# A change to a kernel

A Trainium2 kernel in raw Bass. Each change is traced through the code before it is run; then its result is given, and at the end why.

## The inputs

From the reference program:

~~~python
D_MODEL = 2048
BATCH = 1
SEQ = 256
DEPTH = 2
N_EVEN = (DEPTH + 1) // 2
N_ODD = DEPTH // 2
EPS = 1e-6
DA_WIDTH = D_MODEL // 2
DA_HEADS = 8
DA_HEAD_DIM = DA_WIDTH // DA_HEADS // 2
DA_V_DIM = 2 * DA_HEAD_DIM
ROPE_DIM = DA_HEAD_DIM // 4
ROPE_THETA = 500000.0
Q_BLOCK = 128
RW_WIDTH = D_MODEL // 2
RW_HEAD = 64
RW_HEADS = RW_WIDTH // RW_HEAD
DECAY_LORA = 64
AAA_LORA = 64
GATE_LORA = 32
RW_IN = 3 * RW_WIDTH + DECAY_LORA + AAA_LORA + GATE_LORA
RW_GN_EPS = 64e-5
EVEN_IN = 3 * DA_WIDTH + RW_IN
EVEN_OUT = DA_WIDTH + RW_WIDTH
HG_EXPAND = 128
HG_HEADS = D_MODEL // HG_EXPAND
HG_HEAD_DIM = D_MODEL // HG_HEADS
HG_CHUNK = 64
ODD_IN = 4 * D_MODEL
FFN_HIDDEN = -(-8 * D_MODEL // (3 * 256)) * 256
kernel_name = "hybrid_diffattn_rwkv7_hgrn2_swiglu"
_drawn_inputs = setup_inputs
def setup_inputs(seed: int = 0) -> dict:
    key = jax.random.key(seed)
    ks = iter(list(jax.random.split(key, 32)))
    nrm = lambda shape, scale: jax.random.normal(next(ks), shape, jnp.float32) * scale
    gain = lambda shape: 1.0 + nrm(shape, 0.02)
    D = D_MODEL
    return {
        "x": nrm((BATCH, SEQ, D), 1.0),
        "attn_norm_g": gain((DEPTH, D)),
        "ffn_norm_g": gain((DEPTH, D)),
        "final_norm_g": gain((D,)),
        "even_w_in": nrm((N_EVEN, D, EVEN_IN), D ** -0.5),
        "even_w_out": nrm((N_EVEN, EVEN_OUT, D), EVEN_OUT ** -0.5),
        "da_lambda": nrm((N_EVEN, 4, DA_HEAD_DIM), 0.1),
        "da_subln_g": gain((N_EVEN, DA_V_DIM)),
        "rw_mu": jax.random.uniform(next(ks), (N_EVEN, RW_IN), jnp.float32),
        "rw_w0": jax.random.uniform(next(ks), (N_EVEN, RW_WIDTH), jnp.float32, minval=-6.5, maxval=-1.5),
        "rw_w_up": nrm((N_EVEN, DECAY_LORA, RW_WIDTH), 0.1 * DECAY_LORA ** -0.5),
        "rw_a0": nrm((N_EVEN, RW_WIDTH), 0.1),
        "rw_a_up": nrm((N_EVEN, AAA_LORA, RW_WIDTH), 0.5 * AAA_LORA ** -0.5),
        "rw_g_up": nrm((N_EVEN, GATE_LORA, RW_WIDTH), GATE_LORA ** -0.5),
        "rw_k_k": 0.85 + nrm((N_EVEN, RW_WIDTH), 0.02),
        "rw_k_a": gain((N_EVEN, RW_WIDTH)),
        "rw_r_k": nrm((N_EVEN, RW_HEADS, RW_HEAD), 0.1),
        "rw_ln_w": gain((N_EVEN, RW_WIDTH)),
        "rw_ln_b": nrm((N_EVEN, RW_WIDTH), 0.01),
        "odd_w_in": nrm((N_ODD, D, ODD_IN), D ** -0.5),
        "odd_w_out": nrm((N_ODD, D, D), D ** -0.5),
        "hg_lower_bound": nrm((DEPTH, D), 1.0),
        "hg_norm_g": gain((N_ODD, HG_HEAD_DIM)),
        "ffn_w_gate": nrm((DEPTH, D, FFN_HIDDEN), D ** -0.5),
        "ffn_w_up": nrm((DEPTH, D, FFN_HIDDEN), D ** -0.5),
        "ffn_w_down": nrm((DEPTH, FFN_HIDDEN, D), FFN_HIDDEN ** -0.5),
    }
def setup_inputs(seed=0):
    import zlib
    import numpy as np
    out = dict(_drawn_inputs(seed))
    spreads = {}
    factors = {'ffn_norm_g': 2.744,
     'final_norm_g': 2.94,
     'da_subln_g': 3.776,
     'rw_w_up': 8.0,
     'rw_a0': 2.874,
     'rw_k_k': 7.378,
     'rw_k_a': 5.749,
     'rw_ln_w': 6.233,
     'rw_ln_b': 8.0,
     'hg_norm_g': 7.559}
    for name, (base, spread) in spreads.items():
        noise = np.random.default_rng([zlib.crc32(name.encode()), seed]).standard_normal(out[name].shape)
        drawn = base * np.exp(spread * noise) if base else spread * noise
        out[name] = __import__('jax').numpy.asarray(drawn.astype(out[name].dtype))
    for name, factor in factors.items():
        out[name] = (out[name] * factor).astype(out[name].dtype)
    return out
~~~

## The kernel

This version passes the check below. Parts that the changes do not touch are left out, as marked.

~~~python
from contextlib import ExitStack
import math
import numpy as np
import concourse.bass as bass
from concourse import mybir
F32 = mybir.dt.float32
F32R = mybir.dt.float32r
ACT = mybir.ActivationFunctionType
ALU = mybir.AluOpType
AX = mybir.AxisListType
P = 128
D = 2048
T = 256
KT = D // P
NRW = 8
NHG = 16
FB = 44
PASSES = (16, 16, 12)
# ... lines 19 to 24 left out
NEG_EXP_HALF = -math.exp(-0.5)
LOG_SHIFT = 24
C_ONES, C_HEAD, C_ROT = 0, 128, 256
# ... lines 28 to 35 left out
P_MU, P_W0, P_A0, P_KK, P_KA, P_RK = 0, 3, 4, 5, 6, 7
NPAR = 8
G_ATT0, G_FFN0, G_ATT1, G_FFN1, G_FIN = 0, 16, 32, 48, 64
# ... lines 39 to 41 left out
NG = G_LAM + 256
# ... lines 43 to 65 left out
        for half in range(2):
# ... lines 67 to 69 left out
    low = np.where(i[None, :] <= i[:, None], 0.0, -1e30)
# ... lines 71 to 73 left out
def build(nc, xT, w_even, w_even_out, w_odd, w_odd_out, w_gu, w_down, consts, gains, par, par_ln, wa_up, g_up, out):
    with ExitStack() as ctx:
        def sb(name, shape, dt=F32):
            return ctx.enter_context(nc.sbuf_tensor(name, shape, dt))
# ... lines 78 to 82 left out
        hs = sb("h_split", [P, KT, 2, T], F32R)
        ms = sb("mix_split", [P, KT, 2, T], F32R)
        hh, hl = hs[:, :, 0], hs[:, :, 1]
        mh, ml = ms[:, :, 0], ms[:, :, 1]
# ... lines 87 to 95 stand in the diff
            ap = arena[:, used[0]:used[0] + n]
            used[0] += n
            assert used[0] <= ARENA, used[0]
            if len(shape) == 2:
                ap = ap.rearrange("p (a b) -> p a b", b=shape[1])
            if len(shape) == 3:
                ap = ap.rearrange("p (a b c) -> p a b c", b=shape[1], c=shape[2])
            return ap
# ... lines 104 to 107 left out
        r3 = take(3, T + 1)
        d3 = take(3, T)
        xm = take(3, T)
        lw = take(T)
        ag = take(T)
        b_sum = take(2, P + 1)
# ... lines 114 to 130 left out
        rn = take(T)
        yT = take(T)
        otmp = take(T)
        thw = take(T)
        sgl = take(T)
        wa = take(P)
        gu = take(P)
        pj = take(NPAR)
        pln = take(2)
        aqk = take(2, T)
        av = take(T)
# ... lines 142 to 145 left out
        wt = take(3 * P)
# ... lines 147 to 153 stand in the diff
        gs = take(T)
# ... lines 155 to 161 left out
        In = take(2, P)
# ... lines 163 to 178 stand in the diff
        rot = cst[:, C_ROT:C_ROT + P]
        def level_mask(l):
            return cst[:, C_LVL + l * P:C_LVL + (l + 1) * P]
# ... lines 182 to 184 left out
        omka = small[:, 12:13]
# ... lines 186 to 208 left out
        evac_done = sem("product_evacuated")
# ... lines 210 to 221 stand in the diff
            "at_rot at_sin at_cos at_qk at_s at_sm at_mx at_nb at_p at_rc at_w0 at_w at_wT at_wt at_vT at_vn at_o at_ss at_ln",
            "at_rs at_on at_oT at_out at_hi at_end",
# ... lines 224 to 228 left out
        def waits(eng, count, *names):
            for name in names:
                eng.wait_ge(S[name], count)
# ... lines 232 to 237 left out
            def load(self, sp, src):
                sp.wait_ge(low_done, 2 * self.n + 2)
                sp.dma_start(raw[:, self.raw, 0:self.kt], src).then_inc(landed[self.raw], 16)
            def high(self, act, half):
                ks = slice(half * HALF, half * HALF + HALF)
                act.wait_ge(landed[self.raw], self.loads * 16)
                act.wait_ge(half_done, 2 * self.n + half + 1)
                act.activation(wh[:, self.res, ks], raw[:, self.raw, ks], ACT.Copy).then_inc(high_done, 1)
            def low(self, dve, half):
                ks = slice(half * HALF, half * HALF + HALF)
                dve.wait_ge(high_done, 2 * self.n + half + 1)
                dve.tensor_tensor(wl[:, self.res, ks], raw[:, self.raw, ks],
                                  wh[:, self.res, ks].bitcast(F32), ALU.subtract).then_inc(low_done, 1)
            def tile(self, pe, k, split, incs=(1, 1)):
                if k % HALF == 0:
                    pe.wait_ge(low_done, 2 * self.n + k // HALF + 1 + 2 * RAW)
                if k == 0:
                    pe.wait_ge(evac_done, self.n + 1)
                stop = k == self.kt - 1
                pe.matmul(acc[self.acc][:, 0:2 * T], wh[:, self.res, k], flat(split[:, k]), start=k == 0, stop=stop)
                last = pe.matmul(acc[self.acc][:, 0:T], wl[:, self.res, k], split[:, k, 0], start=False, stop=stop,
                                 skip_group_check=True)
                if k % HALF == HALF - 1 or k == self.kt - 1:
                    if incs[k // HALF]:
                        last.then_inc(half_done, incs[k // HALF])
# ... lines 263 to 278 left out
            def products(self, pe, half, split):
                self.run(pe, range(half * HALF, min(self.kt, half * HALF + HALF)), split)
# ... lines 281 to 286 left out
            def wait_evacuated(self, eng):
                eng.wait_ge(evac_done, self.n + 1 + 2)
        LOWRANK = 0
        EVEN = 2
        EVEN_OUT = EVEN + 6 * NRW
        FFN = []
        n = EVEN_OUT + KT
        for layer in range(2):
# ... lines 295 to 299 left out
            if layer == 0:
                ODD = n
                ODD_OUT = ODD + 4 * NHG
                n = ODD_OUT + KT
        TOTAL = n
        def even_block(j, i=None):
            return lambda u: Block(EVEN + 6 * j + 6 + u, i, 12)
        def evacuated(eng, n):
            eng.wait_ge(evac_done, n + 1 + 2)
# ... lines 309 to 318 stand in the diff
                    Block(EVEN + 6 + u, i, 12).load(sp, w_even[EVEN + 6 + u + 12 * i])
            for n in range(EVEN + 42, EVEN + 48):
                Block(n).load(sp, w_even[n])
            def square(base, w):
                with sp.Fori(0, KT // 4) as i:
                    for u in range(4):
                        Block(base + u, i, 4).load(sp, w[u + 4 * i])
            def ffn(layer):
                first = 0
                for m, (gate_up, down) in zip(PASSES, FFN[layer]):
                    with sp.Fori(0, m // 2) as i:
                        for u in range(4):
                            Block(gate_up + u, i, 4).load(sp, w_gu[layer][2 * first + u + 4 * i])
                    with sp.Fori(0, KT // 4) as i:
                        for u in range(4):
                            Block(down + u, i, 4, kt=m).load(sp, w_down[layer][u + 4 * i][:, first:first + m])
                    first += m
            square(EVEN_OUT, w_even_out)
            ffn(0)
            with sp.Fori(0, NHG) as i:
                for u in range(4):
                    Block(ODD + u, i, 4).load(sp, w_odd[u + 4 * i])
# ... lines 341 to 368 stand in the diff
                act.wait_ge(S["sq_total"], m + 1)
# ... lines 370 to 396 stand in the diff
            act.activation(sgl[0:32], xm[0:32, 1], ACT.Sigmoid).then_inc(S["low_acts"], 1)
# ... lines 398 to 400 left out
            def even_step(j, block, more=True):
                def high(half):
                    if half < 4 or more:
                        block(half // 2).high(act, half % 2)
# ... lines 405 to 492 left out
            even_step(0, even_block(0))
            with act.Fori(0, 3) as i:
# ... lines 495 to 512 stand in the diff
                    with act.Fori(0, m // 2) as i:
# ... lines 514 to 527 stand in the diff
                act.activation(gsig, hg, ACT.Sigmoid).then_inc(S["hg_sig"], 1)
            def odd_step(h, last=False):
# ... lines 530 to 556 left out
                act.activation(aln, ass, ACT.Ln, scale=1.0 / P, bias=c_eps).then_inc(S["hg_ln"], 1)
                act.wait_ge(S["hg_ln"], h + 1)
# ... lines 559 to 605 stand in the diff
            dve.tensor_tensor(sq_all[:, 0:4], sq_all[:, 0:4], sq_all[:, 4:8], ALU.add).then_inc(S["sq_sum"], 4)
            dve.wait_ge(S["sq_sum"], 12)
# ... lines 608 to 614 stand in the diff
            dve.wait_ge(S["lam_dve"], 2)
            dve.reduce_sum(lamt[:, 0:2], lamv, AX.X).then_inc(S["lam_dve"], 1)
            dve.wait_ge(S["lam_act"], 1)
            dve.tensor_tensor(lamt[:, 0:1], lamt[:, 3:4], lamt[:, 2:3], ALU.subtract).then_inc(S["lam_dve"], 1)
# ... lines 619 to 642 stand in the diff
                        block(half // 2).low(dve, half % 2)
                def evacuate(u):
                    if not more and u >= 0:
                        return
                    if 0 <= u < 3:
                        dve.wait_ge(S["rw_xv"], j + 1)
                    elif u in (3, 4):
# ... lines 650 to 669 stand in the diff
                mid = b_sum[:, :, P // 2]
                dve.tensor_scalar(nbm, mid, -1.0, None, ALU.mult).then_inc(S["rw_mid"], 1)
                dve.tensor_scalar(pbm, mid, 1.0, None, ALU.mult).then_inc(S["rw_mid"], 1)
# ... lines 673 to 683 stand in the diff
                dve.wait_ge(S["rw_e2"], 2 * j + 2)
                dve.tensor_tensor(bk[:, 1], d3[:, 0], flat(e2), ALU.mult).then_inc(S["rw_kt"], 1)
# ... lines 686 to 702 stand in the diff
                dve.tensor_tensor(scl, ebm, e1[:, 0, P:P + 1], ALU.mult).then_inc(S["rw_scl"], 1)
                dve.wait_ge(S["at_rot"], j + 1)
                dve.tensor_tensor(aro, bank(3).rearrange("p (a b) -> p a b", a=2), bc(cst[:, C_SIN:C_SIN + T], 2), ALU.mult).then_inc(S["at_sin"], 1)
# ... lines 706 to 774 left out
                dve.tensor_tensor(ml[:, j], atmp, mh[:, j].bitcast(F32), ALU.subtract).then_inc(S["at_end"], 1)
# ... lines 776 to 788 left out
                dve.tensor_tensor(rkb, bank(0)[:, 0:T], xm[:, 2], ALU.mult).then_inc(S["rw_bv"], 1)
# ... lines 790 to 800 left out
                dve.tensor_scalar(mh[:, NRW + j], otmp, 1.0, None, ALU.mult).then_inc(S["rw_hi"], 1)
                dve.wait_ge(S["rw_hi"], j + 1)
# ... lines 803 to 808 stand in the diff
                Block(EVEN + u + 2).low(dve, 1)
            even_step(0, even_block(0))
            with dve.Fori(0, 3) as i:
                for e in range(2):
# ... lines 813 to 819 stand in the diff
                    a, b = this.result(dve)
                    dve.tensor_tensor(x[:, k], x[:, k], a, ALU.add).then_inc(half_added, 1)
                    dve.wait_ge(half_added, k + 1 + first)
# ... lines 823 to 836 stand in the diff
                        one(4 * i + u, u, Block(base + u, i, 4, kt=kt), Block(base + 2 + u, i, 4))
# ... lines 838 to 844 stand in the diff
                        for b in range(2):
# ... lines 846 to 849 left out
                            Block(gate_up + 2 * b + 2, i, 4).low(dve, 1)
# ... lines 851 to 857 stand in the diff
                            dve.wait_ge(S["hid_high"], n + 1)
# ... lines 859 to 874 stand in the diff
                        Block(ODD + 4 + half // 2, h, 4).low(dve, half % 2)
# ... lines 876 to 904 left out
                waits(dve, h + 1, "hg_k")
                if not last:
# ... lines 907 to 913 stand in the diff
# ... lines 914 to 949 left out
                dve.tensor_tensor(ml[:, h], htmp, mh[:, h].bitcast(F32), ALU.subtract).then_inc(S["hg_end"], 1)
# ... lines 951 to 959 left out
# ... lines 960 to 984 stand in the diff
                    Block(n).products(pe, half, hs)
            def even_step(j, block, more=True):
                done = [0]
# ... lines 988 to 993 left out
                if not isinstance(j, int) or j > 0:
                    pe.wait_ge(S["rw_bv"], j)
                pe.wait_ge(S["at_end"], j + 1)
                pe.wait_ge(S["low_acts"], 3)
# ... lines 998 to 1004 stand in the diff
                pe.matmul(bank(2)[:, 0:T], head_ones, d3[:, 2], start=True, stop=True).then_inc(S["rw_ss"], 1)
                pe.wait_ge(S["rw_xv"], j + 1)
# ... lines 1007 to 1056 left out
                dense(4)
# ... lines 1058 to 1063 stand in the diff
                txt(2)
# ... lines 1065 to 1134 left out
                pe.matmul(bank(1)[:, 0:T], gu[0:32], sgl[0:32], start=True, stop=True).then_inc(S["rw_g"], 1)
                dense(KT * 6 - done[0])
                pe.wait_ge(S["rw_yn"], j + 1)
# ... lines 1138 to 1143 stand in the diff
                    even_step(1 + 2 * i + e, even_block(1 + e, i))
# ... lines 1145 to 1155 left out
            def ffn(layer):
                norm(1 + 2 * layer)
                first = FB * layer
                for m, (gate_up, down) in zip(PASSES, FFN[layer]):
                    if gate_up == FFN[layer][0][0]:
                        run(gate_up, 1, hs, skip=2)
                        run(gate_up + 4, m // 2 - 1, hs)
                    else:
                        run(gate_up, m // 2, hs)
                    first += m
                    pe.wait_ge(S["hid_done"], first)
                    run(down, KT // 4, ms, kt=m)
# ... lines 1168 to 1171 left out
            def odd_step(h, last=False):
                def dense(first, end):
                    for part in range(first // HALF, 0 if last else (end - 1) // HALF + 1):
# ... lines 1175 to 1181 stand in the diff
                dense(0, 32)
# ... lines 1183 to 1211 left out
def kernel(x, attn_norm_g, ffn_norm_g, final_norm_g, even_w_in, even_w_out, da_lambda, da_subln_g, rw_mu, rw_w0,
# ... lines 1213 to 1226 left out
    w_even = np.concatenate([lowrank, np.stack(order)])
# ... lines 1228 to 1232 left out
    gains = np.zeros((P, NG), np.float32)
# ... lines 1234 to 1240 left out
    par = np.stack([columns(v) for v in (mu[0:1024], mu[1024:2048], mu[2048:3072], rw_w0[0], rw_a0[0], rw_k_k[0], rw_k_a[0],
                                         a(rw_r_k[0]).reshape(-1))], 2).transpose(1, 0, 2)
    par_ln = np.stack([columns(rw_ln_w[0]), columns(rw_ln_b[0])], 2).transpose(1, 0, 2)
    wa_up = np.concatenate([a(rw_w_up[0]), a(rw_a_up[0])], 0).reshape(P, NRW, P).transpose(1, 0, 2)
    g_up = a(rw_g_up[0]).reshape(32, NRW, P).transpose(1, 0, 2)
    arrays = {
        "xT": a(x)[0].T.reshape(KT, P, T).transpose(1, 0, 2), "w_even": w_even, "w_even_out": blocks(even_w_out[0]),
        "w_odd": w_odd, "w_odd_out": blocks(odd_w_out[0]), "w_gu": w_gu, "w_down": w_down,
# ... lines 1249 to 1255 stand in the diff
    r = run(nc, [arrays], core_ids=[0])
    return np.ascontiguousarray(a(r.results[0]["out"]).transpose(1, 0, 2).reshape(D, T).T.reshape(1, T, D))
~~~

## The check

Each version is built for the chip and then run in the instruction-level simulator with its race detector on. The run must end, and the outputs must be finite and agree with the reference within bounds. A version can fail by a data race, a semaphore race, a deadlock, NaN or inf, wrong values, a read of memory that it has not written, or a refusal by the build. The simulator fills memory that was never written with NaN and refuses most reads of bytes that still belong to an earlier tile.

## Change 1, to the kernel above

~~~diff
--- before.py
+++ after.py
@@ -87,9 +87,10 @@
         cst = sb("constants_sb", [P, C_END])
         gn = sb("gains_sb", [P, NG])
         small = sb("small", [P, 96])
-        ARENA = 17100
+        x = sb("x_residual", [P, KT, T])[:]
+        nrs = sb("norm_scale", [P, T])[:]
+        ARENA = 16785
         arena = sb("arena", [P, ARENA])
-        x = arena[:, 0:KT * T].rearrange("p (k t) -> p k t", t=T)
         used = [0]
         def take(*shape):
             n = int(np.prod(shape))
@@ -147,7 +148,7 @@
         avn = take(2, P)
         on = take(2, P)
         atmp = take(T)
-        used[0] = KT * T
+        used[0] = 0
         hf, hi, hg, hq = take(T), take(T), take(T), take(T)
         fs = take(T)
         gsig = take(T)
@@ -163,16 +164,16 @@
         hon = take(2, P)
         htmp = take(T)
         hpar = take(2)
-        used[0] = KT * T
+        used[0] = 0
         sil = take(2, T)
         gate32 = take(2, T)
         hid32 = take(2, T)
+        used[0] = 0
+        sq_all = take(KT, T)
+        lamv = take(2, 64)
+        used[0] = ARENA - 5 * T
         nsq = take(4, T)
         nss = take(T)
-        nrs = take(T)
-        n32 = take(2, T)
-        lamv = take(2, 64)
-        sq_all = take(KT, T)
         ident = cst[:, C_ID:C_ID + P]
         ones = cst[:, C_ONES:C_ONES + P]
         head_ones = cst[:, C_HEAD:C_HEAD + P]
@@ -210,12 +211,12 @@
         half_added = sem("main_part_added")
         S = {}
         for group in (
-            "consts_in x_in x_back credits sq sq_sum sq_total norm_ln norm_rstd h32 h_high h_low out_done",
+            "consts_in gains_in x_in0 x_in1 x_in2 x_in3 credits sq sq_sum sq_total norm_ln norm_rstd h32 h_high h_low out_done",
             "lam_dve lam_act",
-            "low_zero low_diff low_mixed low_acts",
-            "hid_silu hid_prod hid_high hid_done base_mask",
-            "rw_par rw_late rw_d rw_xr rw_xk rw_xv rw_za rw_sig rw_a rw_lw rw_b rw_mid rw_e1 rw_e2 rw_ebm rw_scl rw_omka rw_sq rw_kk",
-            "rw_ss rw_ssmax rw_ssln rw_rn rw_kkn rw_t1 rw_k2 rw_at rw_kka rw_bt rw_kt rw_rt rw_rk rw_bonus rw_bv rw_vt rw_vn",
+            "dve_once low_mixed low_acts even_scaled",
+            "gate_scaled hid_silu hid_scaled hid_prod hid_high hid_done hg_scaled",
+            "rw_par rw_late rw_xr rw_xk rw_xv rw_za rw_sig rw_a rw_b rw_mid rw_e1 rw_e2 rw_ebm rw_scl rw_sq rw_kk",
+            "rw_ss rw_ssmax rw_ssln rw_rn rw_prep rw_t1 rw_at rw_bt rw_kt rw_rt rw_rk rw_bonus rw_bv rw_vt rw_vn",
             "rw_m1 rw_m2 rw_m3 rw_LTR rw_KTR rw_T0 rw_TT rw_X rw_Z rw_Zs rw_TXT rw_kbT rw_kbn rw_R0 rw_nR0 rw_U0 rw_Us0",
             "rw_S rw_S0 rw_R1 rw_nR1 rw_U1 rw_Us1 rw_y rw_ymean rw_yc rw_ysq rw_yvar rw_yln rw_yrs rw_yn rw_yT rw_yTs",
             "rw_sum rw_g rw_out rw_hi rw_end",
@@ -309,10 +310,17 @@
         block = ctx.enter_context(nc.Block())
         @block.sync
         def _(sp):
-            sp.dma_start(x, xT).then_inc(S["x_in"], 16)
-            sp.dma_start(gn[:], gains).then_inc(S["consts_in"], 16)
-            sp.dma_start(cst[:], consts).then_inc(S["consts_in"], 16)
-            for n in range(LOWRANK, EVEN + 6):
+            def load_x(q):
+                sp.dma_start(x[:, 4 * q:4 * q + 4], xT[:, 4 * q:4 * q + 4]).then_inc(S[f"x_in{q}"], 16)
+            sp.dma_start(gn[:], gains).then_inc(S["gains_in"], 16)
+            load_x(0)
+            Block(LOWRANK).load(sp, w_even[LOWRANK])
+            for q in range(1, 4):
+                load_x(q)
+            for n in range(LOWRANK + 1, LOWRANK + 3):
+                Block(n).load(sp, w_even[n])
+            sp.dma_start(cst[:, C_HEAD:], consts[:, C_HEAD:]).then_inc(S["consts_in"], 16)
+            for n in range(LOWRANK + 3, EVEN + 6):
                 Block(n).load(sp, w_even[n])
             with sp.Fori(0, 3) as i:
                 for u in range(12):
@@ -341,28 +349,76 @@
             square(ODD_OUT, w_odd_out)
             ffn(1)
             for q in range(4):
-                sp.wait_ge(S["h32"], 4 * KT + 4 * q + 4)
+                sp.wait_ge(S["h32"], 4 * q + 4)
                 sp.dma_start(out[:, 4 * q:4 * q + 4], x[:, 4 * q:4 * q + 4]).then_inc(S["out_done"], 16)
             sp.wait_ge(S["out_done"], 64)
+        even_dst = [r3[:, 0, 1:], r3[:, 1, 1:], r3[:, 2, 1:], aqk[:, 0], aqk[:, 1], av]
         @block.gpsimd
         def _(pool):
-            def even_step(j):
-                evacuated(pool, EVEN + 6 * j + 4)
+            def scale(n, dst, done):
+                evacuated(pool, n)
+                pool.tensor_tensor(dst, dst, nrs, ALU.mult).then_inc(S[done], 1)
+            def add_squares(m, rounds):
+                pool.memset(nss, 0.0).then_inc(S["sq_sum"], 1)
+                with pool.Fori(0, rounds) as i:
+                    for u in range(4):
+                        pool.wait_ge(S["sq"], m * KT + 4 * i + u + 1)
+                        pool.wait_ge(S["sq_sum"], m * (KT + 1) + 4 * i + u + 1)
+                        pool.tensor_tensor(nss, nss, nsq[:, u], ALU.add).then_inc(S["sq_sum"], 1)
+            def even_step(j, more=True):
+                def scale_next(u):
+                    if more or u < 0:
+                        scale(EVEN + 6 * j + 6 + u, even_dst[u], "even_scaled")
+                scale_next(-1)
+                pool.wait_ge(S["even_scaled"], 6 * j + 7)
                 pool.wait_ge(S["at_end"], j + 1)
                 for c in range(2):
                     pool.tensor_tensor(qk[:, c], aqk[:, c], cst[:, C_COS:C_COS + T], ALU.mult).then_inc(S["at_cos"], 1)
+                scale_next(0)
+                scale_next(1)
                 pool.wait_ge(S["rw_LTR"], 2 * j + 2)
                 for l in range(1, LEVELS):
                     pool.wait_ge(S["rw_Z"], 6 * j + max(l - 2, 0))
                     pool.tensor_tensor(Xb[:, l % 2], LTR[:, :, 0:P], bc(level_mask(l), 4), ALU.mult).then_inc(S["rw_X"], 1)
-            pool.wait_ge(S["consts_in"], 32)
+                    if l == 4:
+                        scale_next(2)
+                scale_next(3)
+                scale_next(4)
+            def ffn(layer):
+                pool.wait_ge(S["norm_rstd"], 2 + 2 * layer)
+                first = FB * layer
+                for m, (gate_up, down) in zip(PASSES, FFN[layer]):
+                    with pool.Fori(0, m // 2) as i:
+                        for b in range(2):
+                            scale(Block(gate_up + 2 * b, i, 4).n, gate32[:, b], "gate_scaled")
+                            pool.wait_ge(S["hid_silu"], first + 2 * i + b + 1)
+                            pool.tensor_tensor(sil[:, b], sil[:, b], nrs, ALU.mult).then_inc(S["hid_scaled"], 1)
+                    first += m
+                add_squares(2 + 2 * layer, KT // 4)
+            pool.wait_ge(S["norm_rstd"], 1)
+            scale(LOWRANK, r3[:, 0, 1:], "even_scaled")
+            scale(LOWRANK + 1, r3[:, 1, 1:], "even_scaled")
+            for u in range(5):
+                scale(EVEN + u, even_dst[u], "even_scaled")
+            pool.wait_ge(S["consts_in"], 16)
             even_step(0)
             with pool.Fori(0, 3) as i:
                 for e in range(2):
                     even_step(1 + 2 * i + e)
-            even_step(7)
+            even_step(7, more=False)
             waits(pool, NRW + 1, "rw_end", "at_end")
-            pool.dma_start(x, xT).then_inc(S["x_back"], 16)
+            add_squares(1, KT // 4)
+            ffn(0)
+            pool.wait_ge(S["norm_rstd"], 3)
+            for u in range(3):
+                scale(ODD + u, (hf, hi, hg)[u], "hg_scaled")
+            with pool.Fori(0, NHG - 1) as h:
+                for u, dst in enumerate((hq, hf, hi, hg)):
+                    scale(Block(ODD + 3 + u, h, 4).n, dst, "hg_scaled")
+            scale(ODD + 4 * NHG - 1, hq, "hg_scaled")
+            pool.wait_ge(S["hg_end"], NHG + 1)
+            add_squares(3, KT // 4)
+            ffn(1)
         @block.scalar
         def _(act):
             def norm(m):
@@ -370,27 +426,32 @@
                 act.activation(nrs, bank(0)[:, 0:T], ACT.Ln, bias=c_eps, scale=1.0 / D).then_inc(S["norm_ln"], 1)
                 act.wait_ge(S["norm_ln"], m + 1)
                 act.activation(nrs, nrs, ACT.Exp, scale=-0.5).then_inc(S["norm_rstd"], 1)
-                for k in range(KT if m < 4 else 0):
-                    act.wait_ge(S["h32"], m * KT + k + 1)
-                    act.activation(hh[:, k], n32[:, k % 2], ACT.Copy).then_inc(S["h_high"], 1)
+            def high_part(k, gain):
+                act.activation(hh[:, k], x[:, k], ACT.Copy, scale=gain).then_inc(S["h_high"], 1)
             waits(act, 1, "credits")
             act.preload_act_table_set("natural_log_exp_and_others")
-            act.wait_ge(S["x_in"], 16)
+            act.dma_start(wa, wa_up[0]).then_inc(S["rw_par"], 16)
+            act.dma_start(pj, par[0]).then_inc(S["rw_par"], 16)
+            act.dma_start(gu[0:32], g_up[0]).then_inc(S["rw_late"], 16)
+            act.dma_start(pln, par_ln[0]).then_inc(S["rw_late"], 16)
+            act.wait_ge(S["gains_in"], 16)
+            for half in range(2):
+                Block(LOWRANK).high(act, half)
+            for q in range(4):
+                act.wait_ge(S[f"x_in{q}"], 16)
+                for k in range(4 * q, 4 * q + 4):
+                    high_part(k, gn[:, G_ATT0 + k:G_ATT0 + k + 1])
+            for half in range(2):
+                Block(LOWRANK + 1).high(act, half)
             for q in range(4):
                 act.activation(sq_all[:, 4 * q:4 * q + 4], x[:, 4 * q:4 * q + 4], ACT.Square).then_inc(S["sq"], 4)
             act.wait_ge(S["lam_dve"], 3)
             act.activation(lamt[:, 2:4], lamt[:, 0:2], ACT.Exp).then_inc(S["lam_act"], 1)
-            for n in range(2):
-                for half in range(2):
-                    Block(LOWRANK + n).high(act, half)
+            for half in range(2):
+                Block(LOWRANK + 2).high(act, half)
             norm(0)
-            act.dma_start(wa, wa_up[0]).then_inc(S["rw_par"], 16)
-            act.dma_start(pj, par[0]).then_inc(S["rw_par"], 16)
-            act.dma_start(gu[0:32], g_up[0]).then_inc(S["rw_late"], 16)
-            act.dma_start(pln, par_ln[0]).then_inc(S["rw_late"], 16)
-            for n in range(2):
-                for half in range(2):
-                    Block(LOWRANK + n + 2).high(act, half)
+            for half in range(2):
+                Block(LOWRANK + 3).high(act, half)
             act.wait_ge(S["low_mixed"], 2)
             act.activation(thw[0:64], xm[0:64, 0], ACT.Tanh).then_inc(S["low_acts"], 1)
             act.activation(thw[64:128], xm[64:128, 0], ACT.Copy).then_inc(S["low_acts"], 1)
@@ -495,18 +556,24 @@
                 for e in range(2):
                     even_step(1 + 2 * i + e, even_block(1 + e, i))
             even_step(7, even_block(7), more=False)
-            def square(base, before_norm=False):
-                if before_norm:
-                    act.preload_act_table_set("natural_log_exp_and_others")
+            def square(base, norm=None, gain=None):
                 at_end = base + KT == TOTAL
-                with act.Fori(0, KT // 4 - at_end) as i:
-                    for u in range(4):
-                        for half in range(2):
-                            Block(base + 2 + u, i, 4).high(act, half)
-                for n in range(TOTAL - 2, TOTAL if at_end else 0):
-                    for half in range(2):
-                        Block(n).high(act, half)
-            def ffn(layer):
+                if norm is None:
+                    with act.Fori(0, KT // 4) as i:
+                        for u in range(4):
+                            for half in range(2):
+                                Block(base + 2 + u, i, 4).high(act, half)
+                    return
+                act.preload_act_table_set("natural_log_exp_and_others")
+                for k in range(KT):
+                    for half in range(2 if base + k + 2 < TOTAL else 0):
+                        Block(base + k + 2).high(act, half)
+                    Block(base + k).wait_evacuated(act)
+                    if gain is not None:
+                        high_part(k, gn[:, gain + k:gain + k + 1])
+                    act.wait_ge(S["sq_sum"], norm * (KT + 1) + k - 2)
+                    act.activation(nsq[:, k % 4], x[:, k], ACT.Square).then_inc(S["sq"], 1)
+            def ffn(layer, gain):
                 norm(1 + 2 * layer)
                 first = 0
                 for m, (gate_up, down) in zip(PASSES, FFN[layer]):
@@ -514,14 +581,14 @@
                         for b in range(2):
                             for half in range(2):
                                 Block(gate_up + 2 * b + 2, i, 4).high(act, half)
-                            Block(gate_up + 2 * b, i, 4).wait_evacuated(act)
+                            act.wait_ge(S["gate_scaled"], FB * layer + first + 2 * i + b + 1)
                             act.activation(sil[:, b], gate32[:, b], ACT.Silu).then_inc(S["hid_silu"], 1)
                             for half in range(2):
                                 Block(gate_up + 2 * b + 3, i, 4).high(act, half)
                     first += m
-                    square(down, before_norm=first == FB)
-            square(EVEN_OUT, before_norm=True)
-            ffn(0)
+                    square(down, 2 + 2 * layer if first == FB else None, gain)
+            square(EVEN_OUT, 1, G_FFN0)
+            ffn(0, G_ATT1)
             norm(2)
             def gates():
                 act.activation(fs, hf, ACT.Sigmoid).then_inc(S["hg_sig"], 1)
@@ -559,47 +626,41 @@
                 act.activation(ars, aln, ACT.Exp, scale=-0.5).then_inc(S["hg_rs"], 1)
                 if not last:
                     blocks[4].high(act, 1)
-                    evacuated(act, ODD + 4 * h + 6)
+                    act.wait_ge(S["hg_scaled"], 4 * h + 7)
                     act.wait_ge(S["hg_silu"], h + 1)
                     act.wait_ge(S["hg_k"], h + 1)
                     gates()
             for u in range(3):
                 for half in range(2):
                     Block(ODD + u + 2).high(act, half)
-            evacuated(act, ODD + 2)
+            act.wait_ge(S["hg_scaled"], 3)
             gates()
             with act.Fori(0, NHG - 1) as h:
                 odd_step(h)
             odd_step(NHG - 1, last=True)
-            square(ODD_OUT, before_norm=True)
-            ffn(1)
+            square(ODD_OUT, 3, G_FFN1)
+            ffn(1, None)
             norm(4)
         @block.vector
         def _(dve):
-            def add_square(m, k, u):
-                dve.wait_ge(S["sq"], m * KT + k + 1)
-                dve.wait_ge(S["sq_sum"], m * (KT + 1) + k + 1)
-                dve.tensor_tensor(nss, nss, nsq[:, u], ALU.add).then_inc(S["sq_sum"], 1)
-            def norm(m, gain):
-                dve.wait_ge(S["norm_rstd"], m + 1)
-                for k in range(KT):
-                    g = gn[:, gain + k:gain + k + 1]
-                    if m == 4:
-                        dve.scalar_tensor_tensor(x[:, k], x[:, k], g, nrs, ALU.mult, ALU.mult).then_inc(S["h32"], 1)
-                        continue
-                    if k >= 2:
-                        dve.wait_ge(S["h_low"], m * KT + k - 1)
-                    dve.scalar_tensor_tensor(n32[:, k % 2], x[:, k], g, nrs, ALU.mult, ALU.mult).then_inc(S["h32"], 1)
-                    for kk in ([k - 1] if k else []) + ([k] if k == KT - 1 else []):
-                        dve.wait_ge(S["h_high"], m * KT + kk + 1)
-                        dve.tensor_tensor(hl[:, kk], n32[:, kk % 2], hh[:, kk].bitcast(F32), ALU.subtract).then_inc(S["h_low"], 1)
+            def low_part(k, gain):
+                dve.scalar_tensor_tensor(hl[:, k], x[:, k], gain, hh[:, k].bitcast(F32), ALU.mult, ALU.subtract).then_inc(S["h_low"], 1)
             dve.sem_inc(low_done, 2 * RAW)
             for name in ("rw_end", "at_end", "hg_end"):
                 dve.sem_inc(S[name], 1)
             dve.memset(c_eps, EPS)
             dve.memset(c_gn, GN_EPS)
             dve.memset(c_ln08, math.log(1.0 - LAM_INIT))
+            dve.memset(ones, 1.0)
             dve.memset(c_shift, LOG_SHIFT / 2 * math.log(2.0)).then_inc(S["credits"], 1)
+            dve.wait_ge(S["gains_in"], 16)
+            for half in range(2):
+                Block(LOWRANK).low(dve, half)
+            for k in range(KT):
+                dve.wait_ge(S["h_high"], k + 1)
+                low_part(k, gn[:, G_ATT0 + k:G_ATT0 + k + 1])
+            for half in range(2):
+                Block(LOWRANK + 1).low(dve, half)
             dve.wait_ge(S["sq"], KT)
             dve.tensor_tensor(sq_all[:, 0:8], sq_all[:, 0:8], sq_all[:, 8:16], ALU.add).then_inc(S["sq_sum"], 8)
             dve.wait_ge(S["sq_sum"], 8)
@@ -608,7 +669,6 @@
             dve.tensor_tensor(sq_all[:, 0:2], sq_all[:, 0:2], sq_all[:, 2:4], ALU.add).then_inc(S["sq_sum"], 2)
             dve.wait_ge(S["sq_sum"], 14)
             dve.tensor_tensor(nss, sq_all[:, 0], sq_all[:, 1], ALU.add).then_inc(S["sq_sum"], 3)
-            dve.wait_ge(S["consts_in"], 32)
             dve.tensor_tensor(homl, gn[:, G_LB1:G_LB1 + 16], gn[:, G_LB0:G_LB0 + 16], ALU.subtract).then_inc(S["lam_dve"], 1)
             l4 = gn[:, G_LAM:G_LAM + 256].rearrange("p (a b c) -> p a b c", a=2, b=2)
             dve.tensor_tensor(lamv, l4[:, :, 0], l4[:, :, 1], ALU.mult).then_inc(S["lam_dve"], 1)
@@ -619,24 +679,18 @@
             dve.wait_ge(S["lam_dve"], 4)
             dve.tensor_scalar(nlam, lamt[:, 0:1], -LAM_INIT, None, ALU.add).then_inc(S["lam_dve"], 1)
             dve.wait_ge(S["lam_dve"], 5)
-            for n in range(2):
-                for half in range(2):
-                    Block(LOWRANK + n).low(dve, half)
-            norm(0, G_ATT0)
-            dve.wait_ge(S["h_low"], KT)
-            dve.memset(r3[:, :, 0:1], 0.0).then_inc(S["low_zero"], 1)
-            dve.memset(b_sum[:, :, 0:1], 0.0).then_inc(S["low_zero"], 1)
+            dve.memset(r3[:, :, 0:1], 0.0).then_inc(S["dve_once"], 1)
+            dve.memset(b_sum[:, :, 0:1], 0.0).then_inc(S["dve_once"], 1)
             for n in range(2):
                 Block(LOWRANK + n + 2).low(dve, 0)
-                dve.wait_ge(S["low_zero"], 2)
+                dve.wait_ge(S["dve_once"], 2)
                 Block(LOWRANK + n).evacuate(dve, r3[:, n, 1:])
-                Block(LOWRANK + n).wait_evacuated(dve)
-                dve.tensor_tensor(d3[:, n], r3[:, n, 0:T], r3[:, n, 1:], ALU.subtract).then_inc(S["low_diff"], 1)
-                dve.wait_ge(S["low_diff"], n + 1)
+                dve.wait_ge(S["even_scaled"], n + 1)
+                dve.tensor_tensor(d3[:, n], r3[:, n, 0:T], r3[:, n, 1:], ALU.subtract).then_inc(S["dve_once"], 1)
+                dve.wait_ge(S["dve_once"], n + 3)
                 dve.scalar_tensor_tensor(xm[:, n], d3[:, n], gn[:, G_MUW + n:G_MUW + n + 1], r3[:, n, 1:],
                                          ALU.mult, ALU.add).then_inc(S["low_mixed"], 1)
                 Block(LOWRANK + n + 2).low(dve, 1)
-            even_dst = [r3[:, 0, 1:], r3[:, 1, 1:], r3[:, 2, 1:], aqk[:, 0], aqk[:, 1], av]
             def even_step(j, block, more=True):
                 def low(half):
                     if half < 4 or more:
@@ -650,20 +704,20 @@
                         dve.wait_ge(S["at_rot"], j + 1)
                         dve.wait_ge(S["at_cos"], 2 * j + 2)
                     block(u).evacuate(dve, even_dst[u])
-                evacuated(dve, EVEN + 6 * j + 2)
+                dve.wait_ge(S["even_scaled"], 6 * j + 5)
                 dve.wait_ge(S["rw_end"], j + 1)
                 dve.wait_ge(S["rw_par"], 32 * j + 32)
-                dve.tensor_scalar(omka, pj[:, P_KA:P_KA + 1], -1.0, 1.0, ALU.mult, ALU.add).then_inc(S["rw_omka"], 1)
-                dve.tensor_tensor(d3, r3[:, :, 0:T], r3[:, :, 1:], ALU.subtract).then_inc(S["rw_d"], 1)
-                dve.wait_ge(S["rw_d"], j + 1)
+                dve.tensor_scalar(omka, pj[:, P_KA:P_KA + 1], -1.0, 1.0, ALU.mult, ALU.add).then_inc(S["rw_prep"], 1)
+                dve.tensor_tensor(d3, r3[:, :, 0:T], r3[:, :, 1:], ALU.subtract).then_inc(S["rw_prep"], 1)
+                dve.wait_ge(S["rw_prep"], 9 * j + 2)
                 for c, name in ((1, "rw_xk"), (0, "rw_xr"), (2, "rw_xv")):
                     dve.scalar_tensor_tensor(xm[:, c], d3[:, c], pj[:, P_MU + c:P_MU + c + 1], r3[:, c, 1:],
                                              ALU.mult, ALU.add).then_inc(S[name], 1)
                 dve.wait_ge(S["rw_sig"], j + 1)
-                dve.tensor_scalar(lw, lw, NEG_EXP_HALF, None, ALU.mult).then_inc(S["rw_lw"], 1)
+                dve.tensor_scalar(lw, lw, NEG_EXP_HALF, None, ALU.mult).then_inc(S["rw_prep"], 1)
                 waits(dve, j + 1, "rw_xk", "rw_xr", "rw_xv")
                 dve.tensor_scalar(d3[:, 1], xm[:, 1], pj[:, P_KK:P_KK + 1], None, ALU.mult).then_inc(S["rw_kk"], 1)
-                dve.wait_ge(S["rw_lw"], j + 1)
+                dve.wait_ge(S["rw_prep"], 9 * j + 3)
                 for c in range(2):
                     dve.tensor_tensor_scan(b_sum[:, c, 1:], ones, lw[:, c * P:(c + 1) * P], 0.0, ALU.mult, ALU.add).then_inc(S["rw_b"], 1)
                 dve.wait_ge(S["rw_b"], 2 * j + 2)
@@ -673,11 +727,12 @@
                 low(2)
                 waits(dve, j + 1, "rw_ss", "rw_sq")
                 dve.tensor_scalar(d3[:, 2], bank(2)[:, 0:T], 1e-24, None, ALU.max).then_inc(S["rw_ssmax"], 1)
-                waits(dve, j + 1, "rw_a", "rw_omka")
+                dve.wait_ge(S["rw_a"], j + 1)
+                dve.wait_ge(S["rw_prep"], 9 * j + 1)
                 dve.tensor_scalar(d3[:, 0], ag, pj[:, P_KA:P_KA + 1], omka, ALU.mult, ALU.add).then_inc(S["rw_t1"], 1)
                 dve.wait_ge(S["rw_t1"], j + 1)
-                dve.tensor_tensor(d3[:, 0], d3[:, 0], xm[:, 1], ALU.mult).then_inc(S["rw_k2"], 1)
-                dve.wait_ge(S["rw_k2"], j + 1)
+                dve.tensor_tensor(d3[:, 0], d3[:, 0], xm[:, 1], ALU.mult).then_inc(S["rw_prep"], 1)
+                dve.wait_ge(S["rw_prep"], 9 * j + 4)
                 dve.scalar_tensor_tensor(rkb, xm[:, 0], pj[:, P_RK:P_RK + 1], d3[:, 0], ALU.mult, ALU.mult).then_inc(S["rw_rk"], 1)
                 evacuate(-1)
                 low(3)
@@ -686,17 +741,17 @@
                 dve.wait_ge(S["rw_e1"], 2 * j + 2)
                 dve.tensor_tensor(AR[:, :, 1], xm[:, 0].rearrange("p (c t) -> p c t", c=2), e1[:, :, 1:], ALU.mult).then_inc(S["rw_rt"], 1)
                 waits(dve, j + 1, "rw_rn", "rw_kk")
-                dve.tensor_tensor(otmp, rn, rn, ALU.mult).then_inc(S["rw_kkn"], 1)
-                dve.wait_ge(S["rw_kkn"], 4 * j + 1)
-                dve.scalar_tensor_tensor(otmp, otmp, -0.5, d3[:, 2], ALU.mult, ALU.mult).then_inc(S["rw_kkn"], 1)
-                dve.wait_ge(S["rw_kkn"], 4 * j + 2)
-                dve.scalar_tensor_tensor(otmp, otmp, 1.5, rn, ALU.add, ALU.mult).then_inc(S["rw_kkn"], 1)
-                dve.wait_ge(S["rw_kkn"], 4 * j + 3)
-                dve.tensor_tensor(d3[:, 1], d3[:, 1], otmp, ALU.mult).then_inc(S["rw_kkn"], 1)
-                dve.wait_ge(S["rw_kkn"], 4 * j + 4)
+                dve.tensor_tensor(otmp, rn, rn, ALU.mult).then_inc(S["rw_prep"], 1)
+                dve.wait_ge(S["rw_prep"], 9 * j + 5)
+                dve.scalar_tensor_tensor(otmp, otmp, -0.5, d3[:, 2], ALU.mult, ALU.mult).then_inc(S["rw_prep"], 1)
+                dve.wait_ge(S["rw_prep"], 9 * j + 6)
+                dve.scalar_tensor_tensor(otmp, otmp, 1.5, rn, ALU.add, ALU.mult).then_inc(S["rw_prep"], 1)
+                dve.wait_ge(S["rw_prep"], 9 * j + 7)
+                dve.tensor_tensor(d3[:, 1], d3[:, 1], otmp, ALU.mult).then_inc(S["rw_prep"], 1)
+                dve.wait_ge(S["rw_prep"], 9 * j + 8)
                 dve.tensor_tensor(AR[:, :, 0], d3[:, 1].rearrange("p (c t) -> p c t", c=2), e1[:, :, 0:P], ALU.mult).then_inc(S["rw_at"], 1)
-                dve.tensor_tensor(d3[:, 2], d3[:, 1], ag, ALU.mult).then_inc(S["rw_kka"], 1)
-                dve.wait_ge(S["rw_kka"], j + 1)
+                dve.tensor_tensor(d3[:, 2], d3[:, 1], ag, ALU.mult).then_inc(S["rw_prep"], 1)
+                dve.wait_ge(S["rw_prep"], 9 * j + 9)
                 dve.tensor_tensor(bk[:, 0], d3[:, 2], flat(e2), ALU.mult).then_inc(S["rw_bt"], 1)
                 low(4)
                 dve.wait_ge(S["rw_ebm"], j + 1)
@@ -803,6 +858,7 @@
                 dve.tensor_tensor(ml[:, NRW + j], otmp, mh[:, NRW + j].bitcast(F32), ALU.subtract).then_inc(S["rw_end"], 1)
             dve.wait_ge(S["lam_act"], 2)
             dve.tensor_scalar(homl, hlb, -1.0, 1.0, ALU.mult, ALU.add)
+            dve.wait_ge(S["consts_in"], 16)
             for u in range(5):
                 Block(EVEN + u + 2).low(dve, 0)
                 Block(EVEN + u).evacuate(dve, even_dst[u])
@@ -813,7 +869,7 @@
                     even_step(1 + 2 * i + e, even_block(1 + e, i))
             even_step(7, even_block(7), more=False)
             added = [0]
-            def square(base, kt=KT, norm=None):
+            def square(base, kt=KT, norm=None, gain=None):
                 def one(k, u, this, ahead):
                     if ahead is not None:
                         ahead.low(dve, 0)
@@ -823,14 +879,11 @@
                     dve.tensor_tensor(x[:, k], x[:, k], b, ALU.add).then_inc(evac_done, 1)
                     if ahead is not None:
                         ahead.low(dve, 1)
-                    if norm is not None:
-                        this.wait_evacuated(dve)
-                        dve.tensor_tensor(nsq[:, u], x[:, k], x[:, k], ALU.mult).then_inc(S["sq"], 1)
-                        add_square(norm, k, u)
+                    if gain is not None:
+                        dve.wait_ge(S["h_high"], norm * KT + k + 1)
+                        low_part(k, gn[:, gain + k:gain + k + 1] if isinstance(k, int) else gn[:, bass.ds(k + gain, 1)])
                 first = added[0]
                 added[0] += KT
-                if norm is not None:
-                    dve.memset(nss, 0.0).then_inc(S["sq_sum"], 1)
                 at_end = base + KT == TOTAL
                 with dve.Fori(0, KT // 4 - at_end) as i:
                     for u in range(4):
@@ -838,7 +891,6 @@
                 for n in range(TOTAL - 4, TOTAL if at_end else 0):
                     one(n - base, n % 4, Block(n, kt=kt), Block(n + 2) if n + 2 < TOTAL else None)
             def ffn(layer, gain):
-                norm(1 + 2 * layer, gain)
                 first = FB * layer
                 for m, (gate_up, down) in zip(PASSES, FFN[layer]):
                     with dve.Fori(0, m // 2) as i:
@@ -851,7 +903,7 @@
                             Block(gate_up + 2 * b + 3, i, 4).low(dve, 0)
                             up.evacuate(dve, hid32[:, b])
                             up.wait_evacuated(dve)
-                            dve.wait_ge(S["hid_silu"], n + 1)
+                            dve.wait_ge(S["hid_scaled"], n + 1)
                             dve.tensor_tensor(hid32[:, b], sil[:, b], hid32[:, b], ALU.mult).then_inc(S["hid_prod"], 1)
                             dve.wait_ge(S["hid_prod"], n + 1)
                             dve.tensor_scalar(mh[:, 2 * i + b], hid32[:, b], 1.0, None, ALU.mult).then_inc(S["hid_high"], 1)
@@ -859,16 +911,15 @@
                             dve.tensor_tensor(ml[:, 2 * i + b], hid32[:, b], mh[:, 2 * i + b].bitcast(F32), ALU.subtract).then_inc(S["hid_done"], 1)
                             Block(gate_up + 2 * b + 3, i, 4).low(dve, 1)
                     first += m
-                    square(down, kt=m, norm=2 + 2 * layer if first == FB * layer + FB else None)
-            dve.wait_ge(S["x_back"], 16)
-            square(EVEN_OUT, norm=1)
-            ffn(0, G_FFN0)
-            norm(2, G_ATT1)
+                    last = first == FB * layer + FB
+                    square(down, kt=m, norm=2 + 2 * layer, gain=gain if last else None)
+            square(EVEN_OUT, norm=1, gain=G_FFN0)
+            ffn(0, G_ATT1)
             base_mask = level_mask(1)
-            dve.tensor_tensor(base_mask, base_mask, level_mask(0), ALU.add).then_inc(S["base_mask"], 1)
-            dve.wait_ge(S["base_mask"], 1)
-            dve.tensor_tensor(base_mask, base_mask, ident, ALU.add).then_inc(S["base_mask"], 1)
-            dve.wait_ge(S["base_mask"], 2)
+            dve.tensor_tensor(base_mask, base_mask, level_mask(0), ALU.add).then_inc(S["dve_once"], 1)
+            dve.wait_ge(S["dve_once"], 5)
+            dve.tensor_tensor(base_mask, base_mask, ident, ALU.add).then_inc(S["dve_once"], 1)
+            dve.wait_ge(S["dve_once"], 6)
             def odd_step(h, last=False):
                 def low(half):
                     if half < 4 or not last:
@@ -907,7 +958,7 @@
                     lower_bound(h + 1)
                 low(3)
                 dve.wait_ge(S["hg_E"], 3 * h + 2)
-                evacuated(dve, ODD + 4 * h + 3)
+                dve.wait_ge(S["hg_scaled"], 4 * h + 4)
                 dve.tensor_tensor(XX[:, 0], DD[:, 0], hq, ALU.mult).then_inc(S["hg_X"], 1)
                 dve.tensor_tensor(XX[:, 7], DD[:, 7], hk, ALU.mult).then_inc(S["hg_X"], 1)
                 for l in range(1, 4):
@@ -960,25 +1011,29 @@
             with dve.Fori(0, NHG - 1) as h:
                 odd_step(h)
             odd_step(NHG - 1, last=True)
-            square(ODD_OUT, norm=3)
-            ffn(1, G_FFN1)
-            norm(4, G_FIN)
+            square(ODD_OUT, norm=3, gain=G_FFN1)
+            ffn(1, None)
+            dve.wait_ge(S["norm_rstd"], 5)
+            for k in range(KT):
+                dve.scalar_tensor_tensor(x[:, k], x[:, k], gn[:, G_FIN + k:G_FIN + k + 1], nrs, ALU.mult, ALU.mult).then_inc(S["h32"], 1)
         @block.tensor
         def _(pe):
             def norm(m):
+                first = (LOWRANK, FFN[0][0][0], ODD, FFN[1][0][0], None)[m]
+                if m < 4:
+                    for k in range(KT):
+                        pe.wait_ge(S["h_low"], m * KT + k + 1)
+                        Block(first).tile(pe, k, hs)
+                    Block(first + 1).products(pe, 0, hs)
                 pe.wait_ge(S["sq_sum"], (m + 1) * (KT + 1))
                 pe.matmul(bank(0)[:, 0:T], ones, nss, start=True, stop=True).then_inc(S["sq_total"], 1)
                 if m < 4:
-                    first = (LOWRANK, FFN[0][0][0], ODD, FFN[1][0][0])[m]
-                    for k in range(KT):
-                        pe.wait_ge(S["h_low"], m * KT + k + 1)
-                        Block(first).tile(pe, k, hs, (1, 2))
-                        Block(first + 1).tile(pe, k, hs, (0, 1))
+                    Block(first + 1).products(pe, 1, hs)
             def transposed(out, src):
                 return pe.transpose(out, src, ident)
             pe.sem_inc(half_done, 2 * RES)
             pe.sem_inc(evac_done, 2)
-            pe.wait_ge(S["consts_in"], 32)
+            pe.wait_ge(S["credits"], 1)
             norm(0)
             for n in range(LOWRANK + 2, EVEN + 6):
                 for half in range(2):
@@ -998,7 +1053,7 @@
                 pe.wait_ge(S["rw_par"], 32 * j + 32)
                 pe.matmul(bank(5)[:, 0:T], wa[0:64], thw[0:64], start=True, stop=True)
                 pe.matmul(bank(0)[:, 0:T], wa[64:128], thw[64:128], start=True, stop=True).then_inc(S["rw_za"], 1)
-                evacuated(pe, EVEN + 6 * j + 4)
+                pe.wait_ge(S["even_scaled"], 6 * j + 7)
                 pe.matmul(bank(3), rot, flat(aqk), start=True, stop=True).then_inc(S["at_rot"], 1)
                 dense(8)
                 pe.wait_ge(S["rw_sq"], j + 1)
@@ -1058,6 +1113,7 @@
                 z(2)
                 dense(3)
                 pe.wait_ge(S["at_sm"], 2 * j + 2)
+                pe.wait_ge(S["even_scaled"], 6 * j + 8)
                 for c in range(2):
                     last = transposed(bank(4)[:, c * P:(c + 1) * P], av[:, c * P:(c + 1) * P])
                 last.then_inc(S["at_vT"], 1)
@@ -1138,6 +1194,7 @@
                 for c in range(2):
                     last = transposed(bank(1)[:, 256 + c * P:256 + (c + 1) * P], flat(yc)[:, c * P:(c + 1) * P])
                 last.then_inc(S["rw_yT"], 1)
+            pe.wait_ge(S["consts_in"], 16)
             even_step(0, even_block(0))
             with pe.Fori(0, 3) as i:
                 for e in range(2):
@@ -1175,7 +1232,7 @@
                         ks = range(max(first, part * HALF) % KT, (min(end, part * HALF + HALF) - 1) % KT + 1)
                         Block(ODD + 4 + part * HALF // KT, h, 4).run(pe, ks, hs)
                 pe.wait_ge(S["hg_end"], h + 1)
-                evacuated(pe, ODD + 4 * h + 1)
+                pe.wait_ge(S["hg_scaled"], 4 * h + 2)
                 for c in range(2):
                     prod = transposed(bank(5)[:, c * P:(c + 1) * P], hi[:, c * P:(c + 1) * P])
                 prod.then_inc(S["hg_iT"], 1)
@@ -1249,7 +1306,7 @@
         "consts": shape_constants(), "gains": gains, "par": par, "par_ln": par_ln, "wa_up": wa_up, "g_up": g_up,
     }
     arrays = {k: np.ascontiguousarray(v) for k, v in arrays.items()}
-    nc = bacc.Bacc("TRN2", target_bir_lowering=False, num_devices=1)
+    nc = bacc.Bacc("TRN2", target_bir_lowering=False, num_devices=1, dynamic_dma_scratch_size=512)
     aps = {k: nc.dram_tensor(k, v.shape, F32, kind="ExternalInput").ap() for k, v in arrays.items()}
     out = nc.dram_tensor("out", (P, KT, T), F32, kind="ExternalOutput").ap()
     build(nc, *(aps[k] for k in arrays), out)
~~~

### Trace

1. The diff, in order.
- Arena: `x` and `nrs` become own buffers, `ARENA` is 16785, the three groups start at 0, and `sq_all`/`lamv` sit at 0. `nsq`/`nss` sit at `ARENA - 5 * T`; `n32` goes.
- Semaphores: `gains_in`, `x_in0..3`, `dve_once`, `even_scaled`, `gate_scaled`, `hid_scaled`, `hg_scaled`, `rw_prep` arrive; many go.
- SP: split x loads, consts from `C_HEAD`, output wait on `h32` rebased.
- Pool: scales products by `nrs`, sums squares, no longer reloads x.
- Act: `high_part` from x and gain, squares in `square`, new waits.
- DVE: `low_part`, `memset(ones)`, `rw_prep`, no norm pass but the last.
- PE: `norm` reordered, new waits.
- Bacc: `dynamic_dma_scratch_size=512`.

2. Space. x adds 4096 words, nrs 256, and the arena loses 315: +4037 words, 16148 B. The scratch drops from 16 KiB, which the Trainium skill's SBUF page subtracts from 224 KiB, to 512 B, giving back 15872 B. The net is +276 B. `RAW`, `RES`, `C_END` and other takes are left out, so the total cannot be formed. The even group must also fit 16785; its takes are partly left out. The only Pool DMA shown, the x reload, is removed. This stays unproved.

3. Do the overlays collide? `sq_all` and `lamv` cover words 0 to 4223. The early Act DMA writes `wa`. Printed takes before it are 771+768+768+256+256+258 = 3077, plus five takes of 256 (rn to sgl) = 4357, so it lies above 4224. From `wa` on, printed takes total at least 2186, so `wa` starts at 14599 or lower, and `pln` ends at 14865 or lower, below 15505. The hg group used to start at 4096 and end by 17100, so it now ends by 13004, below `nsq`. The even tail may overlap `nss` at 16529, but it is used after norm 0 through `even_scaled`. For norm 1 Pool's memset of `nss` follows `waits(pool, NRW + 1, "rw_end", "at_end")`. Clean.

4. `r3` lies on `sq_all`. Its memset follows `lam_dve >= 5`, later in the DVE stream than the last read of `sq_all`; Act's writes were closed by `wait_ge(S["sq"], KT)`. Closed.

5. Constants. `ones` is `cst[:, 0:128]`, set before the `credits` increment, which PE waits for. The DMA writes from column 128 on, so the bytes are disjoint. Pool, DVE and PE wait `consts_in` 16 before the even steps. `gn` has its own `gains_in`, waited for by Act and DVE. Whether an omitted line still waits for 32 is not visible.

6. Startup deadlock? PE tiles block 0 as `h_low` reaches 1..16, then half of block 1, then waits `sq_sum` 17. DVE supplies low(0), the 16 low parts, low(1), then 8+4+2+3 = 17. Act supplies high(0), 16 high parts, high(1), squares, the lambda exp (`lam_dve` 3 comes from DVE without Pool), high(2) and norm(0). High(2) needs at most the block 0 halves, which PE finishes before `sq_sum`. Pool then scales; DVE waits for `even_scaled` 1 only after evacuating block 0. No cycle.
`dve_once` goes 2 (memsets), then 3 and 4 with waits `n + 3`, then 5 and 6 for the mask. Right.

7. `even_scaled`. Before step 0: 2 low-rank plus EVEN..EVEN+4 = 7. Step j first scales EVEN+6j+5 to 6j+8, then five more to 6j+13. DVE needs r/k/v at 6j+5, Pool and PE need aqk at 6j+7, PE needs av at 6j+8. At j=0 these are 5, 7, 8. At j=3, step 2 ends at 25 = 6*3+7. At j=7 the start is 49 and `scale_next(-1)` makes 50 = 6*7+8; `more=False` drops the rest. Low-rank mixing subtracts after scaling, so the shifted difference is right.

8. Can Pool's in-place scaling race? It waits `evacuated(pool, n)`. Evacuation into r3 follows `rw_xv`, and into aqk follows `at_rot` and `at_cos`. Next readers wait for the scaled count. Could Pool block? `scale_next(-1)` needs DVE's `evacuate(-1)`, printed after `rw_rk` and before `at_sin`; EVEN+6j+5 was multiplied in the previous step or prologue. `scale_next(0)`, `(1)` stand before the X products, and `(2)` stands after `l == 4`. The DVE lines that evacuate 0, 1 and 2 and its waits on the solve are left out, so a cycle there is neither shown nor excluded.

9. `rw_prep`. Nine per step: omka 1, d3 2, lw 3, k2 4, otmp 5, 6, 7, d3[1] 8, d3[2] 9. Waits are 9j+2, +3, +1, +4, then +5 to +9, each after its producer. All come from DVE, so no other increment can meet them. The Trainium skill's VectorE page asks for a semaphore on a same-engine read after write; each has one.

10. Squares in norm m. Act at k waits `sq_sum >= 17m + k - 2`. For m=1, k=4 that is 19 = 17 + memset + one add, so slot 0 has been read. At k=15, 30 = 17+1+12, so add 11 is done and slot 3 is free. At k=0, 15 is already met, and block EVEN_OUT's evacuation implies all `ms` was written. Pool waits `sq` m*16+k+1 and its own previous `sq_sum`. PE needs 17(m+1): 1+16 per norm. A memset while PE still reads old `nss`? Pool passed `norm_rstd` 1 (for norm 1), `norm_rstd` 2+2*layer or `hg_end` first, each later than the previous `sq_total`. Closed.

11. New h. Act writes `hh[:,k]` after `wait_evacuated` of base+k; PE's earlier reads of `hs` precede that product, and the Trainium skill's TensorE page says matmuls complete in program order. DVE waits `h_high` norm*16+k+1: norms 0..3 give 16 each, and intermediate passes have gain None on DVE and norm None on Act. `hl = x*g - hh`, PE waits `h_low` m*16+k+1. Gain reads after `gains_in`. Act takes a [P,1] scale, which its page allows. The right gains are G_ATT0, G_FFN0, G_ATT1, G_FFN1.

12. Does that loop lock? At k Act does high(base+k+2), then waits evacuation k. DVE does ahead.low(0), both adds, ahead.low(1), then waits `h_high`. Act's high parts come before its `sq_sum` wait. At k=14, 15 the first two blocks of the next phase are converted, so PE's norm can finish block one and half of block two before `sq_total`. No cycle. At the end, `base + k + 2 < TOTAL` matches DVE's list.

13. FFN. gate*nrs, silu, times nrs, times raw up: the correct value. `gate_scaled` is FB*layer+first+2i+b+1: layer 0 first 1, pass two first 17, last 44; layer 1 starts 45. Pool's `hid_silu` and DVE's `hid_scaled` use the same numbers. `gate32` and `sil` reuse is held by `hid_scaled`, which implies both the silu and the scaling. `nrs` is rewritten only after PE's `sq_total`, which needs Pool's later adds.

14. HGRN. Initial 3, then hq, hf, hi, hg. hq at 4h+4 (h=0: 4; h=7: 32; h=15: 64), next hg at 4h+7, hi at 4h+2 (2, 30, 62). The final scale gives 3+60+1 = 64. Matches.

15. Output. DVE waits `norm_rstd` 5, so Act's squares of x are finished; `h32` counts 1..16 and SP waits for 4q+4. x survives the even phase as its own buffer, so the reload is unneeded.

16. Weighing. No printed line fails. The riskiest new access is Pool's in-place `scale` of a buffer that others read; `evacuated(pool, n)` before it and the scaled counts after it close that. Left over are the space total, whether an omitted line still waits for `consts_in` 32, and the omitted placing of DVE's evacuations against Pool's X products. The forecast is a pass, with a hang or a refusal as the alternatives.

Verdict before the run: it passes the check (chance of passing: 77 in 100).

### Result

The version passed the check. It also gave the right result on a Trainium2 chip.

## Why change 1 passed

A near version failed with a data race:

~~~text
RaceCondition: Single-core race (core 0)
WRITE(arena) without proper synchronization with prior op WRITE(arena) that updates rw_par to 16, but this WRITE only waited on rw_par >= 0. The prior op is SDMA packets on HWDGE queue of Activation (qActDynamicHW) engines 0,1,2,3,4,5,6,7,8,9,10,11,12,13,14,15 (#0 on engine 0).
Prior Instruction I-1805 : ACT DMACopy out=[dt.float32@arena_set+12423:[[16785, 128], [1, 128]]] in=[dt.float32@wa_up_set:[[128, 128], [1, 128]]] queue=qActDynamicHW mode=Copy oob_is_err=True cce_op=AluOpType.bypass single_packet=False ant_dge_precooked=True  update:S[rw_par]+=16
[cut]
~~~

From that version to this one (the hunks that bear on the fault; one other is left out):

~~~diff
--- before.py
+++ after.py
@@ -169,7 +169,8 @@
         gate32 = take(2, T)
         hid32 = take(2, T)
-        used[0] = ARENA - (KT + 5) * T - 128
+        used[0] = 0
+        sq_all = take(KT, T)
         lamv = take(2, 64)
-        sq_all = take(KT, T)
+        used[0] = ARENA - 5 * T
         nsq = take(4, T)
         nss = take(T)
~~~

The fragile place is the overlay of the start-up scratch on the even-phase arena. Act issues `act.dma_start(wa, wa_up[0])` before its squares into `sq_all`, and nothing between them waits for `rw_par`. Only disjoint bytes keep that legal, and `used[0] = 0` before `sq_all = take(KT, T)` gives them. `sq_all` is words 0 to 4095 and `lamv` 4096 to 4223, while the message puts the `wa` destination at `arena_set+12423`, 128 words long. With `gu`, `pj` and `pln` following, the early loads fill 12423 to 12688. `nsq` starts at 15505.

The near version set `used[0] = ARENA - (KT + 5) * T - 128`, which is 11281. `lamv` took 11281 to 11408 and `sq_all` 11409 to 15504, over all four loads. The first Square, words 11409 to 12432, already meets `wa`. The message names I-1805, the DMA into `wa`, as the earlier write and says the later write only waited on `rw_par >= 0`. That later write is likely this Square, since the text is cut before its name. The deciding rule comes from the message: a compute write to bytes that an earlier DMA writes must be ordered behind that DMA's completion, here by a wait on `rw_par`. The DMA page agrees that only the full completion count shows the data has landed.

The trace in hindsight. The forecast was right. Step 3 decided it: it placed `wa` between 4357 and 14599, and so above `lamv`'s last word 4223 and, with `pln`, below `nsq` at 15505. The message's 12423 lies inside that bracket. One reason in step 13 is incomplete: `hid_scaled` comes before DVE reads `sil`, so it alone does not hold the reuse of `sil`. DVE's `hid_prod` wait before it evacuates the next gate into that slot does, since Act's next silu there waits for `gate_scaled`. The conclusion of that step stands. The result settles the doubts of steps 2, 5 and 8: the allocation fits, no omitted wait asks `consts_in` for 32, and Pool's X products do not lock against DVE's evacuations. Those three rested on left-out lines. Step 6 also leaned on the unprinted `RES` for high(2). Step 16 ranked Pool's in-place scaling as the riskiest access; the near version broke at the overlay of step 3 instead.

To carry over. When scratch is moved within an arena whose groups share bytes, or a DMA is issued earlier, compute the word ranges of both and look for a wait on the DMA's semaphore wherever they overlap.
